# A change to a kernel

A Trainium2 kernel in Tile for eight cores. Each change is traced through the code before it is run; then its result is given, and at the end why.

## The inputs

From the reference program:

~~~python
D_MODEL = 1024
BATCH = 1
SEQ = 256
DEPTH = 2
HY_WIDTH = 512
HY_SHORT = 3
HY_BANDS = 16
HY_EMB = 1 + 2 * HY_BANDS
HY_FILT = 64
HY_TARGET = 1e-2
HY_FAST_PCT = 0.3
HY_SLOW_PCT = 1.5
S5_WIDTH = 512
S5_GROUP = 16
S5_GROUPS = S5_WIDTH // S5_GROUP
S5_STATE = 64
SSD_WIDTH = 1024
SSD_HEADDIM = 64
SSD_HEADS = SSD_WIDTH // SSD_HEADDIM
SSD_GROUPS = 2
SSD_STATE = 128
SSD_CONV = 5
SSD_CHUNK = 128
FFN_HIDDEN = 2816
FFN_CONV = 3
N_BRANCH = 3
EPS = 1e-6
HY_IN = 3 * HY_WIDTH
SSD_BC = SSD_GROUPS * SSD_STATE
SSD_XBC = SSD_WIDTH + 2 * SSD_BC
GATE_COLS = N_BRANCH * D_MODEL
IN_COLS = HY_IN + S5_WIDTH + SSD_WIDTH + SSD_XBC + 2 * SSD_HEADS + GATE_COLS
IN_SPLITS = (HY_IN,
             HY_IN + S5_WIDTH,
             HY_IN + S5_WIDTH + SSD_WIDTH,
             HY_IN + S5_WIDTH + SSD_WIDTH + SSD_XBC,
             HY_IN + S5_WIDTH + SSD_WIDTH + SSD_XBC + 2 * SSD_HEADS)
kernel_name = 'hybrid_hyena_s5_ssd_encoder'
_first_inputs = setup_float32
~~~

The reference program's inputs, by name, type and shape, before any split over the cores:

~~~text
x: bfloat16 [1, 256, 1024]
norm_mix: bfloat16 [2, 1024]
w_in: bfloat16 [2, 1024, 7712]
hy_short_w: bfloat16 [2, 3, 1536]
hy_short_b: bfloat16 [2, 1536]
hy_w1: bfloat16 [2, 33, 64]
hy_b1: bfloat16 [2, 64]
hy_freq: bfloat16 [2, 2, 64]
hy_w2: bfloat16 [2, 64, 64]
hy_b2: bfloat16 [2, 64]
hy_w3: bfloat16 [2, 64, 1024]
hy_decay: bfloat16 [2, 1024]
hy_bias: bfloat16 [2, 512]
s5_a_re: bfloat16 [2, 2, 32, 64]
s5_a_im: bfloat16 [2, 2, 32, 64]
s5_log_dt: bfloat16 [2, 2, 32]
s5_b_re: bfloat16 [2, 2, 32, 64, 16]
s5_b_im: bfloat16 [2, 2, 32, 64, 16]
s5_c_re: bfloat16 [2, 2, 32, 16, 64]
s5_c_im: bfloat16 [2, 2, 32, 16, 64]
s5_d: bfloat16 [2, 512]
s5_w_glu: bfloat16 [2, 512, 512]
s5_b_glu: bfloat16 [2, 512]
ssd_conv_w: bfloat16 [2, 5, 1536]
ssd_conv_b: bfloat16 [2, 1536]
ssd_a_log: bfloat16 [2, 2, 16]
ssd_dt_bias: bfloat16 [2, 2, 16]
ssd_d: bfloat16 [2, 16]
ssd_norm: bfloat16 [2, 1024]
p_a: bfloat16 [2, 512, 1024]
p_b: bfloat16 [2, 512, 1024]
p_c: bfloat16 [2, 1024, 1024]
w_out: bfloat16 [2, 1024, 1024]
norm_ffn: bfloat16 [2, 1024]
ffn_up: bfloat16 [2, 1024, 5632]
ffn_conv_w: bfloat16 [2, 3, 5632]
ffn_conv_b: bfloat16 [2, 5632]
ffn_down: bfloat16 [2, 2816, 1024]
norm_final: bfloat16 [1024]
~~~

## The kernel

This version passes the check below. Parts that the changes do not touch are left out, as marked.

~~~python
import math
import ml_dtypes
import numpy as np
import concourse.bass as bass
from concourse import mybir
BF = mybir.dt.bfloat16
F32 = mybir.dt.float32
A = mybir.AluOpType
AF = mybir.ActivationFunctionType
AX = mybir.AxisListType
RG = [list(range(8))]
ALL = ("core_a", "core_b", "hbm")
# ... lines 13 to 67 left out
def kernel(tc, ins, outs):
    nc = tc.nc
    V, S, G, PE, SP = nc.vector, nc.scalar, nc.gpsimd, nc.tensor, nc.sync
    pid = SP.partition_id()
    grp = pid // 4
    GD = G
    pg = G.partition_id()
    gg = pg // 4
    out = outs[0]
    sb = tc.sbuf_pool(name="sb", bufs=1)
    pp = tc.psum_pool(name="pp", bufs=5)
    zp = tc.psum_pool(name="zp", bufs=2)
    wp = tc.psum_pool(name="wp", bufs=1)
    with sb as pool, pp as psp, zp as zpool, wp as wpool, tc.manual_schedule():
        def st(shape, dt, name, tag=None, bufs=None):
            kw = {}
# ... lines 84 to 90 stand in the diff
        def warm(n):
            for _ in range(n):
                PE.matmul(wps[:], wsrc[:, 0:128], wsrc[:], start=True, stop=True)
        def pst(name, dt=F32):
            return psp.tile([128, 512 if dt == F32 else 1024], dt, name=name, tag="ps")
        def zst(name):
            return zpool.tile([128, 512], F32, name=name, tag="zz")
        def tt(o, a, b, op=A.mult, eng=None):
            return (eng or V).tensor_tensor(out=o, in0=a, in1=b, op=op)
        def ttg(o, a, b, op=A.mult):
            G.tensor_tensor(out=o, in0=a, in1=b, op=op)
        def ts(o, a, s1, op0=A.mult, s2=None, op1=None, eng=None):
            if op1 is None:
                (eng or V).tensor_scalar(out=o, in0=a, scalar1=s1, scalar2=None, op0=op0)
            else:
                (eng or V).tensor_scalar(out=o, in0=a, scalar1=s1, scalar2=s2, op0=op0, op1=op1)
        def stt(o, a, s, b, op0=A.mult, op1=A.add):
            V.scalar_tensor_tensor(out=o, in0=a, scalar=s, in1=b, op0=op0, op1=op1)
        def act(o, i, f, **k):
            return S.activation(o, i, f, **k)
# ... lines 111 to 126 left out
            def close(self):
                self.cm.__exit__(None, None, None)
        PM = "R (a b) f -> S (R a) b f"
        PLAIN = "R p f -> S p R f"
# ... lines 131 to 138 stand in the diff
        W = {}
        def gated(d, after):
            if after is not None:
                tc.add_manual_dep(d.ins, after.ins.name, mybir.DependencyInfo(mybir.DependencyClass.Sync, mybir.DependencyReason.DATA),
                                  reason="a weight load behind the exchange that it would delay")
        def load_win(l, what, after=None):
            src = ins["w_in"][l].rearrange("(p b) n -> p b n", b=8)
            cols = lambda w, c, n, base: SP.dma_start(out=w[:, :, c:c + n], in_=src[:, :, bass.ds(base, n)])
            if what in ("B", "C", "x", "z"):
                if ("ssd", l) not in W:
                    W["ssd", l] = st([128, 8, 512], BF, f"wssd{l}")
                c, base = {"B": (0, 4096 + grp * 128), "C": (128, 4352 + grp * 128),
                           "x": (256, 3072 + pid * 128), "z": (384, 2048 + pid * 128)}[what]
                d = cols(W["ssd", l], c, 128, base)
            elif what in ("vu", "xx"):
                if ("hs", l) not in W:
                    W["hs", l] = st([128, 8, 256], BF, f"whs{l}")
                w = W["hs", l]
# ... lines 157 to 162 left out
            elif what == "dt":
                wd = st([128, 8, 4], BF, f"wdt{l}")
                d = SP.dma_start(out=wd[:].rearrange("p b (d h) -> p b d h", d=2),
                             in_=src[:, :, 4608:4640].rearrange("p b (d h) -> p b d h", d=2)[:, :, :, bass.ds(pid * 2, 2)])
                W["dt", l] = wd
            elif what == "gate":
                w = st([128, 8, 384], BF, f"wg{l}")
                d = [cols(w, j * 128, 128, 4640 + 1024 * j + pid * 128) for j in range(3)][0]
                W["gate", l] = w
            gated(d, after)
        GATE = []
        def load_merge(l, after=None):
# ... lines 175 to 188 left out
        def load_ffn(l):
# ... lines 190 to 200 left out
        cw, cb = ins["ssd_conv_w"], ins["ssd_conv_b"]
# ... lines 202 to 219 left out
        are = st([128, 8], BF, "are")
        aim = st([128, 8], BF, "aim")
        ldt = st([128, 8], BF, "ldt")
# ... lines 223 to 228 left out
        V.memset(bexp[:], 0.0)
        dtb = st([128, 2, 4], BF, "dtb")
        alog = st([128, 2, 4], BF, "alog")
        zt = st([33, 256], F32, "zt")
        SP.dma_start(out=nm0[:], in_=ins["norm_mix"][0].rearrange("(p b) -> p b", b=8))
        ldv = ins["s5_log_dt"].rearrange("l d (q g) -> g (l d q)", g=2)
        for g in range(2):
            SP.dma_start(out=ldt[g * 64:(g + 1) * 64, :], in_=ldv[g].partition_broadcast(64))
        SP.dma_start(out=c32[:], in_=nc.inline_tensor(ca32, name="c_id32")[:])
        SP.dma_start(out=are[:], in_=ins["s5_a_re"].rearrange("l d (q g) n -> (g n) (l d q)", g=2))
        SP.dma_start(out=aim[:], in_=ins["s5_a_im"].rearrange("l d (q g) n -> (g n) (l d q)", g=2))
        load_win(0, "vu")
        for ri, nm in enumerate(("s5_b_re", "s5_b_im")):
            bv = ins[nm].rearrange("l d (q g) n c -> g n (l d q) c", g=2)
            for g in range(2):
                SP.dma_start(out=bexp[g * 64:(g + 1) * 64, ri, :, g * 16:(g + 1) * 16], in_=bv[g])
# ... lines 245 to 250 stand in the diff
            vrow(SP, "cw" + nm, 10, [(lj(cw[:, :, bass.ds(off, 128)]), 0, 128)])
            vrow(SP, "cb" + nm, 2, [(cb[:, bass.ds(off, 128)], 0, 128)])
        vrow(SP, "hw2", 6, [(lj(hw[:, :, bass.ds(1024 + pid * 64, 64)]), 0, 64)])
        vrow(SP, "hb2", 2, [(hb[:, bass.ds(1024 + pid * 64, 64)], 0, 64)])
        load_win(0, "B")
        vrow(SP, "hw1", 6, [(lj(hw[:, :, bass.ds(512 + pid * 64, 64)]), 0, 64), (lj(hw[:, :, bass.ds(pid * 64, 64)]), 64, 64)])
        vrow(SP, "hb1", 2, [(hb[:, bass.ds(512 + pid * 64, 64)], 0, 64), (hb[:, bass.ds(pid * 64, 64)], 64, 64)])
        load_win(0, "C")
        ssd_rows("B", 1024 + grp * 128)
        ssd_rows("C", 1280 + grp * 128)
        load_win(0, "x")
# ... lines 262 to 268 left out
        GD.dma_start(out=hdec[:], in_=ins["hy_decay"].rearrange("l (d c) -> l d c", d=2)[:, :, bass.ds(pg * 64, 64)].partition_broadcast(128))
# ... lines 270 to 275 left out
        GD.dma_start(out=w3b[:], in_=ins["hy_w3"].rearrange("l k (d c) -> (l k) d c", d=2)[:, :, bass.ds(pg * 64, 64)])
        for ri, nm in enumerate(("s5_c_re", "s5_c_im")):
            GD.dma_start(out=c2[:, ri], in_=ins[nm].rearrange("l d g c n -> (g c) (l d) n"))
        newvec("vecB")
        vrow(GD, "ds", 2, [(ins["s5_d"][:, :], 64, 64)])
        vrow(GD, "hbias", 2, [(ins["hy_bias"][:, :], 0, 64)])
        vrow(GD, "dx", 2, [(ins["ssd_d"][:, :].unsqueeze(2).to_broadcast([2, 2, 64]), 0, 128)])
        vrow(GD, "snorm", 2, [(ins["ssd_norm"][:, bass.ds(pg * 128, 128)], 0, 128)])
        dft = st([128, 2048], BF, "dft")
        SP.dma_start(out=dft[:], in_=nc.inline_tensor(cd, name="c_dft")[:])
# ... lines 286 to 291 left out
        SP.dma_start(out=xown[:], in_=ins["x"][0].rearrange("(b p) d -> p b d", p=128)[:, :, bass.ds(pid * 128, 128)])
        vrow(SP, "nmix", 2, [(ins["norm_mix"][:, bass.ds(pid * 128, 128)], 0, 128)])
        vrow(SP, "nffn", 2, [(ins["norm_ffn"][:, bass.ds(pid * 128, 128)], 0, 128)])
        fw, fb = ins["ffn_conv_w"], ins["ffn_conv_b"]
        FT = ((0, 8), (8, 8), (16, 6))
        for hf in range(2):
            fws = lj(fw[:, :, bass.ds(hf * 2816 + pid * 352, 352)])
            fbs = fb[:, bass.ds(hf * 2816 + pid * 352, 352)]
            for i, (o, nb) in enumerate(FT):
                vrow(SP, f"fw{hf}{i}", 6, [(fws[:, o * 16:(o + nb) * 16], 0, 16 * nb)])
                vrow(SP, f"fb{hf}{i}", 2, [(fbs[:, o * 16:(o + nb) * 16], 0, 16 * nb)])
        bgl = st([128, 2, 4], BF, "bgl")
        SP.dma_start(out=bgl[:], in_=ins["s5_b_glu"].rearrange("l (p b) -> p l b", b=4))
        nfin = st([128, 128], BF, "nfin")
        SP.dma_start(out=nfin[:], in_=ins["norm_final"][:].partition_broadcast(128))
        load_ffn(0)
        onesf = st([128, 1], BF, "onesf")
        V.memset(onesf[:], 1.0)
        mhalf = st([128, 2], F32, "mhalf")
        V.memset(mhalf[:], -0.5)
        epsc = st([128, 1], F32, "epsc")
        V.memset(epsc[:], EPS)
        ones8 = st([8, 128], F32, "ones8")
        V.memset(ones8[:], 1.0)
        halfpi = st([128, 1], F32, "halfpi")
        V.memset(halfpi[:], math.pi / 2)
        sqj = st([128, 1024], BF, "sqj", tag="s5p2")
        ss0 = st([128, 2], F32, "ss0")
        rs0 = st([128, 2], F32, "rs0")
        S.preload_act_table_set("natural_log_exp_and_others")
        P8 = lambda nm: st([128, 8], F32, "p8_" + nm)
        dt8, x8, mag8 = P8("dt"), P8("x"), P8("mag")
# ... lines 324 to 330 stand in the diff
        for k in range(4):
            pt = pst("xt", BF)
            for j in range(2):
                for b in range(2):
                    PE.transpose(pt[:, j * 256 + b * 128:j * 256 + (b + 1) * 128],
# ... lines 336 to 343 stand in the diff
        act(mag8[:], x8[:], AF.Exp)
        tt(th8[:], aim[:], dt8[:])
        ts(th8[:], th8[:], 1.0 / TWO_PI)
        ts(k8[:], th8[:], MAGIC, A.add)
        stt(th8[:], k8[:], -MAGIC, th8[:], A.add, A.subtract)
        ts(th8[:], th8[:], -1.0)
# ... lines 350 to 353 left out
        def transpose_vec(i):
            v, n = vecs[i]
            pt = pst("vt", BF)
            PE.transpose(pt[:, 0:n], v[0:n, :], ident[0:n, 0:n])
            act(vT[i][:, 0:n], pt[:, 0:n], AF.Copy)
# ... lines 359 to 362 left out
        def diag(name, l, key, idx, eng):
            d = st([128, 128], BF, f"dg_{name}_{l}", tag=(f"dg_{name}" if name[0] == "f" else None))
            if eng is S:
                act(d[:], ident, AF.Copy, scale=vcol(key, idx))
            else:
                ts(d[:], ident, vcol(key, idx), eng=eng)
            D[name, l] = d
        def diags(l, what, eng):
            if what == "mix":
                for nm in ("B", "C", "x"):
                    for j in range(5):
                        diag(f"{nm}{j}", l, "cw" + nm, 5 * l + j, eng)
# ... lines 375 to 404 left out
        def s5_params_a():
            ts(em8[:], tm8[:], -1.0, A.mult, 1.0, A.add)
            V.reciprocal(em8[:], em8[:])
            tt(em8[:], em8[:], tm8[:])
            ts(em8[:], em8[:], 2.0)
            ts(msk8[:], x8[:], 1.0, A.is_gt)
            ts(e2[:], mag8[:], 3e38, A.min, -1.0, A.add)
            tt(e2[:], e2[:], em8[:], A.subtract)
            tt(e2[:], e2[:], msk8[:])
            tt(em8[:], em8[:], e2[:], A.add)
        def s5_params_b():
# ... lines 416 to 418 left out
            V.reciprocal(den8[:], den8[:])
# ... lines 420 to 431 left out
        def s5_cst():
            for k in range(2):
                ts(cst[:, :, :, k * 64:(k + 1) * 64], c2[:], parity[:, k:k + 1], eng=G)
        def s5_bt(l):
# ... lines 436 to 442 left out
            V.tensor_copy(bt[64:128, :], pt[64:128, 0:512])
            BT[l] = bt
        def s5_cw(l):
            pt = pst("ct", BF)
            for ri in range(2):
# ... lines 448 to 454 stand in the diff
            tt(mm[1][:], ci, fib)
            tt(mm[2][:], cr, fib)
            tt(mm[3][:], ci, frb)
            tt(cw_[:, 0], mm[0][:], mm[1][:], A.subtract)
            tt(cw_[:, 1], mm[1][:], mm[0][:], A.subtract)
            stt(cw_[:, 2], mm[2][:], -1.0, mm[3][:], A.mult, A.subtract)
# ... lines 461 to 465 left out
        def s5_turn_a(l, dr, turn, kk):
            for i in (2 * dr, 2 * dr + 1):
                ts(turn[:, i, :], (iota_f if i < 2 else iota_b), th8[:, l * 4 + i:l * 4 + i + 1])
        def s5_turn_b(l, dr, turn, kk):
            w = slice(2 * dr, 2 * dr + 2)
            ts(kk[:, w], turn[:, w], MAGIC, A.add)
# ... lines 472 to 505 left out
        def filter_a():
            p1 = pst("hf")
# ... lines 508 to 510 left out
        def filter_b(h1):
            p2 = pst("hf")
            for l in range(2):
                o = slice(l * 64, (l + 1) * 64)
                PE.matmul(p2[o, 0:256], w2f[o, :], h1[o, :], start=True, stop=True)
            return sin_layer(p2[:, 0:256], 1, st([128, 256], F32, "hf2"))
        def filter_c(l, h2):
            hk = st([128, 2, 128], F32, "hk")
            hab = st([128, 2, 128], BF, "hab")
            p3 = pst("hf")
            for b in range(2):
                PE.matmul(p3[:, b * 128:(b + 1) * 128], h2[l * 64:(l + 1) * 64, b * 128:(b + 1) * 128], w3f[l * 64:(l + 1) * 64, :], start=True, stop=True)
            for b in range(2):
                tt(hk[:, b, :], p3[:, b * 128:(b + 1) * 128], hdl[l, b][:])
            act(hab[:].rearrange("p b c -> p (b c)"), hk[:].rearrange("p b c -> p (b c)"), AF.Abs)
            return hk, hab
        def filter_d(l, hk, hab):
# ... lines 528 to 541 left out
        def filter_e(l):
# ... lines 543 to 556 left out
        bgf = st([128, 2, 4], F32, "bgf")
# ... lines 558 to 573 left out
        def rstd_rows(es):
# ... lines 575 to 578 left out
            GATE[:] = [act(o[:], o[:], AF.Exp, scale=-0.5)]
            return o
        def bcast(rr):
            ps = pst("rb")
            for j in range(2):
                PE.matmul(ps[:, j * 128:(j + 1) * 128], rr[:, j:j + 1].to_broadcast([128, 128]), ident32, start=True, stop=True)
            o = st([128, 256], F32, "rbc", bufs=2)
            V.tensor_copy(o[:], ps[:, 0:256])
            return o
        def ssq_rows(sq, o):
            ps = pst("ssq")
            PE.matmul(ps[0:1, 0:256], onesf[:], sq[:], start=True, stop=True)
            V.tensor_copy(o[:], ps[0:1, 0:256])
        def proj(w, c0, m, hh):
            ps = pst("proj")
            for b in range(8):
                PE.matmul(ps[0:m, 0:256], w[:, b, c0:c0 + m], hh[:, b, :], start=b == 0, stop=b == 7)
            return ps
        def padded(ps, m, pad, name, rb, bufs=1):
            t = st([128, 256 + 2 * pad], BF, name, bufs=bufs)
            V.memset(t[0:m, 0:pad], 0.0)
            V.memset(t[0:m, 256 + pad:256 + 2 * pad], 0.0)
            GATE[:] = [V.tensor_tensor(out=t[0:m, pad:pad + 256], in0=ps[0:m, 0:256], in1=rb[0:m, :], op=A.mult)]
            return t
        def dconv(t, names, l, m):
            ps = pst("conv")
            n = len(names)
            for j, nm in enumerate(names):
                PE.matmul(ps[0:m, 0:256], D[nm, l][0:m, 0:m], t[0:m, j:j + 256], start=j == 0, stop=j == n - 1)
            return ps
        hf = {}
        xres0 = st([128, 256], F32, "xres", tag="xres", bufs=2)
# ... lines 611 to 617 stand in the diff
            esq = st([8, 1, 256], F32, "esqc")
            R = {}
            XX = st([128, 2, 4, 256], BF, "X")
            X = [XX[:, 0], XX[:, 1]]
# ... lines 622 to 630 left out
            def dt_proj():
                R["pdt"] = pst("pdt")
                for b in range(2):
                    for k in range(8):
                        PE.matmul(R["pdt"][:, b * 4:(b + 1) * 4], h[:, k, b * 128:(b + 1) * 128], wdt[:, k, :], start=k == 0, stop=k == 7)
            def dt_raw():
                for b in range(2):
                    stt(zz[:, b, :], R["pdt"][:, b * 4:(b + 1) * 4], rr[:, b:b + 1], dtb[:, l, :], A.mult, A.add)
            zf = zz[:].rearrange("p b j -> p (b j)")
            def softplus_act():
                R["na"] = na = st([128, 8], F32, "dna")
                act(na[:], zf, AF.Abs)
                act(na[:], na[:], AF.Exp, scale=-1.0)
                act(na[:], na[:], AF.Ln, bias=1.0)
            def softplus():
                na = R["na"]
                stt(dtv[:].rearrange("p b j -> p (b j)"), zf, 0.0, na[:], A.max, A.add)
                stt(abf[:], dtv[:], -1.0, ea[:, l:l + 1, :].to_broadcast([128, 2, 4]), A.mult, A.mult)
            def cumsums():
                pn = pst("ncs")
                def acc(o, terms):
                    for i, (a_, b_) in enumerate(terms):
                        PE.matmul(o, a_, b_, start=i == 0, stop=i == len(terms) - 1)
                acc(pn[:, 0:2], [(triu, abf[:, 0, 0:2])])
                acc(pn[:, 2:4], [(tril, abf[:, 0, 2:4]), (ones, abf[:, 1, 2:4])])
                acc(pn[:, 4:6], [(ones, abf[:, 0, 0:2]), (triu, abf[:, 1, 0:2])])
                acc(pn[:, 6:8], [(tril, abf[:, 1, 2:4])])
                ts(ncs[:], pn[:, 0:8], -1.0)
            def decays():
                E = [st([128, 768], BF, f"E{hh}") for hh in range(2)]
# ... lines 661 to 685 left out
            def s5_in(dr):
                for q in range(2):
                    ps = pst("bu")
                    pr = slice(64 + 32 * q, 96 + 32 * q)
                    for ri in range(2):
                        PE.matmul(ps[:, ri * 256:(ri + 1) * 256], BT[l][pr, (dr * 2 + ri) * 128:(dr * 2 + ri + 1) * 128],
                                  R["t2"][pr, 1:257], start=True, stop=True)
                    act(XX[:, :, dr * 2 + q, :], ps[:].rearrange("p (a b) -> p a b", a=2), AF.Copy)
            def s5_prods(dr):
                tcos, tsin = TAB[l]
                w = slice(dr * 2, dr * 2 + 2)
                tt(pa[0][:, w], X[0][:, w], tcos[:, w])
                tt(pa[1][:, w], X[1][:, w], tsin[:, w])
                tt(pa[2][:, w], X[1][:, w], tcos[:, w])
                tt(pa[3][:, w], X[0][:, w], tsin[:, w])
            def s5_add(dr, im):
                w = slice(dr * 2, dr * 2 + 2)
                fl = lambda t: t[:, w].rearrange("p a b -> p (a b)")
                ps = zst("zi" if im else "zr")
                PE.matmul(ps[:], ident, fl(pa[2 * im]), start=True, stop=False)
                PE.matmul(ps[:], nident if im else ident, fl(pa[2 * im + 1]), start=False, stop=True)
                R["z", dr, im] = ps
            def s5_scan(dr, im):
                src, dst = R["z", dr, im], (zi if im else zr)
                for q in range(2):
                    i = dr * 2 + q
                    m_ = mag8[:, l * 4 + i:l * 4 + i + 1].to_broadcast([128, 256])
# ... lines 713 to 717 left out
            def s5_post(dr):
                tcos, tsin = TAB[l]
                if dr == 0:
                    R["qa"] = [st([128, 4, 256], BF, f"s5q{i}", tag=f"s5p{i}") for i in range(4)]
                qa = R["qa"]
                w = slice(dr * 2, dr * 2 + 2)
                tt(qa[0][:, w], zr[:, w], tcos[:, w])
                tt(qa[1][:, w], zi[:, w], tsin[:, w])
                tt(qa[2][:, w], zr[:, w], tsin[:, w])
                tt(qa[3][:, w], zi[:, w], tcos[:, w])
            def s5_out(dr):
                if dr == 0:
                    R["pu"] = [zst(f"s5y{q}") for q in range(2)]
                    for q in range(2):
                        PE.matmul(R["pu"][q][32 * q:32 * q + 32, 0:256], D["ds", l][64:128, 64 + 32 * q:96 + 32 * q], R["t2"][64:128, 1:257], start=True, stop=False)
                for j, ci in ((0, 0), (1, 1), (2, 2), (3, 2)):
                    for q in range(2):
                        PE.matmul(R["pu"][q][32 * q:32 * q + 32, 0:256], CW[l][:, ci, dr * 2 + q, :], R["qa"][j][:, dr * 2 + q, :], start=False,
                                  stop=(dr == 1 and j == 3))
            def send_g():
                for q in range(2):
                    act(msgg[32 * q:32 * q + 32, :], R["pu"][q][32 * q:32 * q + 32, 0:256], AF.Gelu_apprx_tanh)
                E1.send(eg[:], msgg[0:64, :], PM, dict(a=16, b=4))
            def hy_convs():
                c2_ = pst("conv")
                for j in range(3):
                    PE.matmul(c2_[0:64, 0:256], D[f"h2{j}", l][0:64, 0:64], R["t2"][0:64, j:j + 256], start=j == 0, stop=j == 2)
                c1 = dconv(R["t1"], [f"h1{j}" for j in range(3)], l, 128)
                R["hv"], R["hx"] = st([64, 256], BF, "hv"), st([128, 256], BF, "hx")
                act(R["hv"][:], c2_[0:64, 0:256], AF.Identity, bias=vcol("hb2", l)[0:64])
                act(R["hx"][:], c1[:, 0:256], AF.Identity, bias=vcol("hb1", l))
            def hy_spectrum():
                s_ = st([64, 256], BF, "hs")
# ... lines 751 to 758 left out
                    for fb_ in range(2):
                        o = (ri * 2 + fb_) * 64
                        for b in range(2):
                            PE.matmul(pS[:, o:o + 64], mat[:, b, fb_ * 128:(fb_ + 1) * 128], sT[:, b, :], start=b == 0, stop=b == 1)
# ... lines 763 to 774 stand in the diff
                    PE.matmul(pY[64:128, 0:256], q1[:, i * 64:(i + 1) * 64], icos[:, i % 2, :], start=False, stop=False)
                for i in range(4):
                    PE.matmul(pY[64:128, 0:256], q2[:, i * 64:(i + 1) * 64], isin[:, i % 2, :], start=False, stop=i == 3)
                R["pY"] = pY
            def send_ya():
                tt(msg[64:128, :], R["pY"][64:128, 0:256], R["hx"][64:128, :])
                E1.send(eya[:], msg[64:128, :], PM, dict(a=16, b=4))
            def ssd_conv(nm):
                c = dconv(R["t" + nm], [f"{nm}{j}" for j in range(5)], l, 128)
                R["s" + nm] = st([128, 256], BF, "s" + nm.upper())
                act(R["s" + nm][:], c[:, 0:256], AF.Silu, bias=vcol("cb" + nm, l))
            def ssd_scores():
                pg = pst("G")
                for b in range(2):
                    PE.matmul(pg[:, b * 256:(b + 1) * 256], R["sB"][:, b * 128:(b + 1) * 128], R["sC"][:], start=True, stop=True)
                R["gs"] = st([128, 512], BF, "gs")
                act(R["gs"][:], pg[:], AF.Copy)
            def ssd_xd():
                px = pst("xT", BF)
                for b in range(2):
                    PE.transpose(px[:, b * 128:(b + 1) * 128], R["sx"][:, b * 128:(b + 1) * 128], ident)
                R["xd"] = []
                for dr in range(2):
                    x_ = st([128, 4, 64], BF, f"xd{dr}")
# ... lines 799 to 810 stand in the diff
                act(t_[:], p[:, 0:256], AF.Copy)
                ttg(t_[:], t_[:], rb[:])
                return t_
            def ssd_z():
                R["zs"] = scaled(proj(wssd, 384, 128, h), "zs")
            def ssd_z_silu():
                R["sz"] = st([128, 256], F32, "sz")
                act(R["sz"][:], R["zs"][:], AF.Silu)
            def gates():
                R["gt"] = [scaled(proj(wg, i * 128, 128, h), f"gt{i}") for i in range(3)]
# ... lines 821 to 827 stand in the diff
                    o = slice(hh * 64, (hh + 1) * 64)
                    M = R["M", hh]
                    PE.matmul(py[o, 0:256], D["dx", l][:, o], R["sx"][:], start=True, stop=False)
                    PE.matmul(py[o, 0:128], xd[1][:, hh, :], M[:, 512:640], start=False, stop=False)
# ... lines 832 to 837 stand in the diff
                act(msgc[:], yz[:], AF.Copy, scale=vcol("snorm", l))
# ... lines 839 to 856 stand in the diff
                for k in range(4):
                    PE.matmul(pg[:, 0:256], W["glu", l][:, k, :].rearrange("p (q e) -> p q e", e=4)[:, :, b], eg[:, k, :], start=k == 0, stop=k == 3)
                th = st([128, 256], BF, f"gth{b}")
                act(th[:], pg[:, 0:256], AF.Tanh, scale=0.5, bias=bgf[:, l, b:b + 1])
                R["th", b] = th
            def glu_mult(b):
                stt(yb[:, b, :], R["th", b][:], 1.0, eg[:, b, :], A.add, A.mult)
            def pad(nm, w, c0, p):
# ... lines 865 to 878 stand in the diff
                s5_in(0)
                s5_turn_a(0, 1, *turns0)
                s5_turn_b(0, 1, *turns0)
                ts(tm8[:], x8[:], 1.0, A.min, 0.5, A.mult)
                hf["a"] = filter_a()
# ... lines 884 to 961 stand in the diff
                ts(wh[:, 0:1], vcol("nffn", 0), 0.5)
                ts(wh[:, 1:2], vcol("nffn", 1), 0.5)
                pt = pst("xt", BF)
# ... lines 965 to 1024 stand in the diff
            xw = st([128, 256], F32, "xw")
            S.preload_act_table_set("natural_log_exp_and_others")
            pA = pst("mA")
            for b in range(4):
# ... lines 1029 to 1032 left out
            pB = pst("mB")
            for b in range(4):
                PE.matmul(pB[:, 0:256], wb[:, b, :], yb[:, b, :], start=b == 0, stop=b == 3)
            pC = pst("mC")
            for b in range(8):
                PE.matmul(pC[:, 0:256], wc[:, b, :], eyc[:, b, :], start=b == 0, stop=b == 7)
            mB = st([128, 256], F32, "mB", tag="zs2")
            stt(mB[:], gt[1][:], 1.0, pB[:, 0:256], A.add, A.mult)
            stt(mA[:], mB[:], 0.5, mA[:], A.mult, A.add)
            gc = st([128, 256], F32, "gc", tag="sz")
            mC = st([128, 256], F32, "mC", tag="yz")
            stt(gc[:], gt[2][:], 1.0, prb[:], A.add, A.mult)
            tt(mC[:], pC[:, 0:256], gc[:])
            mm_ = st([128, 256], BF, "mm")
            GATE[:] = [tt(mm_[:], mC[:], mA[:], A.add)]
# ... lines 1048 to 1050 left out
            warm(WARM[0])
# ... lines 1052 to 1060 left out
        def norm_exchange(xn, ms, cols, nwarm, fill=None):
            warm(nwarm[0])
            sq = st([128, 256], BF, "sqx")
# ... lines 1064 to 1072 left out
            rb = rstd_rows(es)
            rr = rstd_cols(es) if cols else None
            return ex, rr, rb
        def ffn(l, xn, hn, rb, fills=()):
# ... lines 1077 to 1096 left out
            def gate(i, cv, sg):
# ... lines 1098 to 1134 left out
        def final(xn, ea_):
# ... lines 1136 to 1164 left out
            for tb in range(2):
                o = st([128, 8, 128], BF, f"fo{tb}", tag=f"s5p{tb}")
                k = 8 if tb == 0 else 5
                ts(o[:, 0:k], ef[:, 0:k, tb * 128:(tb + 1) * 128], rr[:, tb:tb + 1])
                if k < 8:
                    act(o[:, k:8], ef[:, k:8, tb * 128:(tb + 1) * 128], AF.Copy, scale=rr[:, tb:tb + 1])
                SP.dma_start(out=ov[:, tb, :], in_=o[:].rearrange("p r c -> p (r c)"))
        def ffn_diags(l):
            for hf_, eng in ((0, V), (1, S)):
                for i in range(3):
                    for j in range(3):
                        diag(f"f{hf_}{i}{j}", l, f"fw{hf_}{i}", 3 * l + j, eng)
        def fill_em0():
            load_win(1, "B", GATE[0])
            load_win(1, "C")
            ffn_diags(0)
        def fill_ex0():
            hf["k"] = filter_c(1, hf["h2"])
            for nm in ("B", "C"):
                for j in range(5):
                    diag(f"{nm}{j}", 1, "cw" + nm, 5 + j, G)
            for j in range(3):
                diag(f"h1{j}", 1, "hw1", 3 + j, V)
                diag(f"h2{j}", 1, "hw2", 3 + j, V)
            for j in range(5):
                diag(f"x{j}", 1, "cwx", 5 + j, V)
        def fill_act0():
            s5_tables(1, *turns1)
            s5_bt(1)
            filter_e(1)
            for nm in ("dx", "ds", "hbias"):
                diag(nm, 1, nm, 1, V)
            s5_cw(1)
        r = mixers(0, h, rs0, None)
        xn, ms = merge(0, xres0, *r, fill_em0)
# ... lines 1200 to 1206 stand in the diff
        ea_ = ffn(0, xn, hn, rb, (lambda: s5_turn_a(1, 0, *turns1), lambda: s5_turn_b(1, 0, *turns1),
                                  lambda: filter_d(1, *hf["k"]),
                                  lambda: s5_turn_a(1, 1, *turns1), lambda: s5_turn_b(1, 1, *turns1)))
        fill_act0()
        xres, ms = ffn_out(0, xn, xw, ea_)
        S.preload_act_table_set("natural_log_exp_and_others")
        h, rr, rb = norm_exchange(xres, ms, True, WARM[3])
        r = mixers(1, h, rr, rb)
        xn, ms = merge(1, xres, *r, lambda: ffn_diags(1))
        hn, rr, rb = norm_exchange(xn, ms, False, WARM[1])
        ea_ = ffn(1, xn, hn, rb)
        final(xn, ea_)
~~~

## The check

Each version is built for the chip and then run in the instruction-level simulator with its race detector on. The run must end, and the outputs must be finite and agree with the reference within bounds. A version can fail by a data race, a semaphore race, a deadlock, NaN or inf, wrong values, a read of memory that it has not written, or a refusal by the build. The simulator fills memory that was never written with NaN and refuses most reads of bytes that still belong to an earlier tile. Tile gives a tile its slot at its first write; tiles of one tag take their slots in the order in which the code first writes them, while other ready work may be reordered; a deadlock over slots is found when the kernel is built. The race detector takes semaphore waits and drains, with what follows from them, as order. Queue order serves between TensorE's matmuls and transposes, except in the row-tile case below; on another engine it does not order a compute instruction's write after an earlier compute instruction's read, whatever the distance. It also counts as data races, when nothing orders them, two engines on one PSUM bank and 32-partition quadrant, reads included; two matmuls from different row tiles of one tiling mode into one bank and quadrant; and two Pool instructions in which different Q7 cores both read or both write the same 16 partitions, the cores being counted from each operand's start partition. A wait on an engine's compute instruction covers its earlier compute instructions. Most reads of SBUF or PSUM bytes last written under another tensor's name are refused, padding included.

## Change 1, to the kernel above

~~~diff
--- before.py
+++ after.py
@@ -84,7 +84,7 @@
             if bufs is not None:
                 kw["bufs"] = bufs
             return pool.tile(shape, dt, name=name, tag=tag or name, **kw)
-        WARM = [4, (4, 4), 6, (4, 4), 8]
+        WARM = [4, (4, 4), 6, (5, 5), 8]
         wsrc = st([128, 512], BF, "wsrc")
         V.memset(wsrc[:], 0.0)
         wps = wpool.tile([128, 512], F32, name="wps")
@@ -131,8 +131,9 @@
         ca, cd = _consts_bf()
         cbf = st([128, 896], BF, "cbf")
         xin = st([128, 2, 1024], BF, "xin", tag="turn")
+        c_bf = nc.inline_tensor(ca, name="c_bf")
+        SP.dma_start(out=cbf[:, 0:128], in_=c_bf[:, 0:128])
         SP.dma_start(out=xin[:], in_=ins["x"][0].rearrange("(b p) d -> p b d", p=128))
-        SP.dma_start(out=cbf[:], in_=nc.inline_tensor(ca, name="c_bf")[:])
         ident, triu, ones, tril = (cbf[:, i * 128:(i + 1) * 128] for i in range(4))
         triu_ones, ones_tril = cbf[:, 128:384], cbf[:, 256:512]
         neg_l, neg_u, nident = cbf[:, 512:640], cbf[:, 640:768], cbf[:, 768:896]
@@ -245,6 +246,7 @@
         SP.dma_start(out=dtb[:].rearrange("p l j -> p (l j)"), in_=ins["ssd_dt_bias"].rearrange("l d h -> (l d h)").partition_broadcast(128))
         SP.dma_start(out=alog[:].rearrange("p l j -> p (l j)"), in_=ins["ssd_a_log"].rearrange("l d h -> (l d h)").partition_broadcast(128))
         load_win(0, "dt")
+        SP.dma_start(out=cbf[:, 128:896], in_=c_bf[:, 128:896])
         SP.dma_start(out=zt[:], in_=nc.inline_tensor(cz, name="c_zt")[:])
         load_win(0, "xx")
         def ssd_rows(nm, off):
@@ -324,7 +326,9 @@
         th8, k8 = P8("th"), P8("k")
         den8, dd8 = P8("den"), P8("dd")
         ea = st([128, 2, 4], F32, "ea")
-        act(sqj[:], xin[:, 0, :], AF.Square, accum_out=ss0[:, 0:1])
+        for b in range(2):
+            act(sqj[:], xin[:, b, :], AF.Square, accum_out=ss0[:, b:b + 1])
+        act(dt8[:], ldt[:], AF.Exp)
         nm0f = st([128, 8], F32, "nm0f")
         V.tensor_copy(nm0f[:], nm0[:])
         h = st([128, 8, 256], BF, "ex")
@@ -336,8 +340,6 @@
                                  xin[:, b, :].rearrange("p (d e) -> p d e", e=8)[:, :, 2 * k + j], ident)
             ts(h[:, 2 * k, :], pt[:, 0:256], nm0f[:, 2 * k:2 * k + 1])
             act(h[:, 2 * k + 1, :], pt[:, 256:512], AF.Copy, scale=nm0f[:, 2 * k + 1:2 * k + 2])
-        act(dt8[:], ldt[:], AF.Exp)
-        act(sqj[:], xin[:, 1, :], AF.Square, accum_out=ss0[:, 1:2])
         act(rs0[:], ss0[:], AF.Ln, scale=1.0 / 1024, bias=epsc[:])
         act(rs0[:], rs0[:], AF.Exp, scale=-0.5)
         tt(x8[:], are[:], dt8[:])
@@ -448,7 +450,7 @@
                 for dr in range(2):
                     PE.transpose(pt[:, (ri * 2 + dr) * 64:(ri * 2 + dr) * 64 + 64], cst[:, ri, l * 2 + dr, :], ident[0:64, 0:64])
             cw_ = st([128, 3, 4, 32], BF, f"CW{l}")
-            mm = [st([128, 4, 32], F32, f"cwm{i}", tag=("sB", "sC", "sX", "q1")[i]) for i in range(4)]
+            mm = [st([128, 4, 32], F32, f"cwm{i}", tag=("hang", "zs2", "yz", "y2")[i]) for i in range(4)]
             cr, ci = (pt[:, i * 128:(i + 1) * 128].rearrange("p (a b) -> p a b", a=4) for i in range(2))
             frb, fib = (f_[:, l * 4:(l + 1) * 4].unsqueeze(2).to_broadcast([128, 4, 32]) for f_ in (fr8, fi8))
             tt(mm[0][:], cr, frb)
@@ -611,7 +613,7 @@
         wh = st([128, 2], F32, "wh")
         def mixers(l, h, rr, rb):
             first = l == 0
-            wssd, whs, wg, wdt = (W[k, l] for k in ("ssd", "hs", "gate", "dt"))
+            wssd, whs, wg, wdt = (W.get((k, l)) for k in ("ssd", "hs", "gate", "dt"))
             eg = st([128, 4, 256], BF, "eg")
             eya = st([128, 4, 256], BF, "eya")
             eyc = st([128, 8, 256], BF, "eyc")
@@ -763,12 +765,15 @@
                 ssb = st([128, 256], BF, "specs")
                 act(ssb[:], pS[:, 0:256], AF.Copy)
                 R["s"], R["S"] = s_, ssb
-            def hy_products():
+            def hy_q():
                 k1, k2 = KS[l]
                 q1 = st([128, 256], BF, "q1")
                 q2 = st([128, 256], BF, "q2")
                 tt(q1[:], R["S"][:], k1[:])
                 tt(q2[:], R["S"][:], k2[:])
+                R["q"] = q1, q2
+            def hy_mm():
+                q1, q2 = R["q"]
                 pY = pst("hy")
                 PE.matmul(pY[64:128, 0:256], D["hbias", l][0:64, 0:64], R["s"][:], start=True, stop=False)
                 for i in range(4):
@@ -799,12 +804,12 @@
                     tt(x_[:].rearrange("p (b h) c -> p b h c", b=2), px[:, 0:256].rearrange("p (b h c) -> p b h c", b=2, h=2),
                        dtv[:, :, dr * 2:dr * 2 + 2].unsqueeze(3).to_broadcast([128, 2, 2, 64]))
                     R["xd"].append(x_)
-            def ssd_m(E, hh):
+            def ssd_m(E, hh, eng=G):
                 gs = R["gs"]
                 m_ = st([128, 768], BF, f"M{hh}")
-                ttg(m_[:, 0:512], E[hh][:, 0:512], gs[:])
-                ttg(m_[:, 512:768].rearrange("p (a c) -> p a c", a=2), E[hh][:, 512:768].rearrange("p (a c) -> p a c", a=2),
-                    gs[:].rearrange("p (a c) -> p a c", c=128)[:, 0:4:3, :])
+                tt(m_[:, 0:512], E[hh][:, 0:512], gs[:], eng=eng)
+                tt(m_[:, 512:768].rearrange("p (a c) -> p a c", a=2), E[hh][:, 512:768].rearrange("p (a c) -> p a c", a=2),
+                   gs[:].rearrange("p (a c) -> p a c", c=128)[:, 0:4:3, :], eng=eng)
                 R["M", hh] = m_
             def scaled(p, name):
                 t_ = st([128, 256], F32, name)
@@ -821,7 +826,7 @@
             def gate_tanhs():
                 for t_ in R["gt"]:
                     act(t_[:], t_[:], AF.Tanh, scale=0.5)
-            def send_yc():
+            def y_mm():
                 py = pst("y")
                 xd = R["xd"]
                 for hh in range(2):
@@ -832,6 +837,9 @@
                     PE.matmul(py[o, 128:256], xd[0][:, 2 + hh, :], M[:, 640:768], start=False, stop=False)
                     PE.matmul(py[o, 0:256], xd[0][:, hh, :], M[:, 0:256], start=False, stop=False)
                     PE.matmul(py[o, 0:256], xd[1][:, 2 + hh, :], M[:, 256:512], start=False, stop=True)
+                R["py"] = py
+            def send_yc():
+                py = R["py"]
                 msgc = st([128, 256], BF, "msgc", bufs=2)
                 yz = st([128, 256], F32, "yz")
                 tt(yz[:], py[:, 0:256], R["sz"][:])
@@ -839,18 +847,15 @@
                 E1.send(eyc[:], msgc[:], PM, dict(a=16, b=8))
                 sq = st([128, 256], BF, "sqc")
                 act(sq[:], yz[:], AF.Square)
+                R["sq"] = sq
+            def send_ssq():
+                sq = R["sq"]
                 sqm = st([1, 256], F32, "sqcm", bufs=2)
-                glu_mm(0)
-                glu_mm(1)
                 ps = pst("ssq")
                 PE.matmul(ps[0:1, 0:256], onesf[:], sq[:], start=True, stop=True)
                 GATE[:] = [V.tensor_copy(sqm[:], ps[0:1, 0:256])]
                 E1.send(esq[:], sqm[:], PM, dict(a=1, b=1))
                 E1.close()
-                glu_mm(2)
-                glu_mm(3)
-                for b in range(4):
-                    glu_mult(b)
             yb = st([128, 4, 256], BF, "yb", tag="turnk")
             def glu_mm(b):
                 pg = pst("glu")
@@ -865,14 +870,13 @@
                 R["t" + nm] = padded(proj(w, c0, 128, h), 128, p, {"1": "padh1", "2": "padh2"}.get(nm, "pad" + nm), rb)
             E1 = Exchange([eg[:], eya[:], eyc[:], esq[:]])
             if first:
-                warm(2)
+                warm(5)
+                rb = bcast(rs0)
                 p2 = proj(whs, 128, 128, h)
-                rb = bcast(rs0)
                 R["t2"] = padded(p2, 128, 1, "padh2", rb)
                 S.preload_act_table_set("silu_and_others")
+                warm(2)
                 s5_bt(0)
-                dt_proj()
-                warm(2)
                 filter_params()
                 s5_cst()
                 s5_tables(0, *turns0, drs=(0,))
@@ -884,78 +888,138 @@
                 s5_tables(0, *turns0, drs=(1,))
                 s5_in(1)
                 s5_prods(0)
+                dt_proj()
                 p1 = proj(whs, 0, 128, h)
-                pB = proj(wssd, 0, 128, h)
                 s5_add(0, 0)
                 s5_add(0, 1)
+                pB = proj(wssd, 0, 128, h)
                 h1 = hf["a"]()
                 s5_sins()
+                s5_prods(1)
+                R["t1"] = padded(p1, 128, 1, "padh1", rb)
+                s5_scan(0, 0)
+                s5_scan(0, 1)
+                hf["b"] = filter_b(h1)
+                pC = proj(wssd, 128, 128, h)
                 dt_raw()
-                R["t1"] = padded(p1, 128, 1, "padh1", rb)
-                s5_prods(1)
+                s5_add(1, 0)
+                s5_add(1, 1)
                 transpose_vec(0)
                 transpose_vec(1)
-                hf["b"] = filter_b(h1)
+                R["tB"] = padded(pB, 128, 2, "padB", rb)
+                s5_scan(1, 0)
+                s5_scan(1, 1)
+                px = proj(wssd, 256, 128, h)
+                for nm in ("B", "C"):
+                    for j in range(5):
+                        diag(f"{nm}{j}", 0, "cw" + nm, j, G)
+                for j in range(3):
+                    diag(f"h1{j}", 0, "hw1", j, S)
+                    diag(f"h2{j}", 0, "hw2", j, S)
+                h2 = hf["b"]()
+                hf["h2"] = h2
+                for j in range(5):
+                    diag(f"x{j}", 0, "cwx", j, S)
+                R["tC"] = padded(pC, 128, 2, "padC", rb)
+                R["tx"] = padded(px, 128, 2, "padx", rb)
+                hy_convs()
+                s5_post(0)
+                s5_post(1)
+                ssd_conv("x")
+                ssd_conv("B")
+                ssd_conv("C")
+                ssd_z()
+                hf["k"] = filter_c(0, h2)
+                ssd_scores()
+                hy_spectrum()
+                gates()
+                ssd_z_silu()
+                S.preload_act_table_set("natural_log_exp_and_others")
+                act(ea[:], alog[:], AF.Exp)
+                softplus_act()
+                s5_params_a()
+                s5_params_b()
+                softplus()
+                cumsums()
+                s5_cw(0)
+                diag("ds", 0, "ds", 0, V)
+                E = decays()
+                s5_out(0)
+                s5_out(1)
+                filter_d(0, *hf["k"])
+                ssd_m(E, 0)
+                ssd_m(E, 1, V)
+                filter_e(0)
+                for nm in ("dx", "hbias"):
+                    diag(nm, 0, nm, 0, V)
+                S.preload_act_table_set("gelu_apprx_tanh_and_others")
+                send_g()
+                transpose_vec(2)
+                ts(bgf[:], bgl[:], 0.5)
+            else:
+                p2 = proj(whs, 128, 128, h)
+                dt_proj()
+                R["t2"] = padded(p2, 128, 1, "padh2", rb)
+                load_win(1, "gate", GATE[0])
+                wg = W["gate", 1]
+                load_merge(1)
+                load_ffn(1)
+                s5_in(0)
+                s5_in(1)
+                dt_raw()
+                p1 = proj(whs, 0, 128, h)
+                softplus_act()
+                s5_prods(0)
+                s5_add(0, 0)
+                s5_add(0, 1)
+                s5_prods(1)
+                softplus()
+                pB = proj(wssd, 0, 128, h)
+                cumsums()
                 pC = proj(wssd, 128, 128, h)
                 s5_scan(0, 0)
                 s5_scan(0, 1)
+                E = decays()
                 s5_add(1, 0)
                 s5_add(1, 1)
+                R["t1"] = padded(p1, 128, 1, "padh1", rb)
                 R["tB"] = padded(pB, 128, 2, "padB", rb)
-                for j in range(3):
-                    diag(f"h1{j}", 0, "hw1", j, V)
-                    diag(f"h2{j}", 0, "hw2", j, V)
-                for nm in ("B", "C"):
-                    for j in range(5):
-                        diag(f"{nm}{j}", 0, "cw" + nm, j, G)
-                for j in range(5):
-                    diag(f"x{j}", 0, "cwx", j, S)
+                S.preload_act_table_set("silu_and_others")
+                s5_scan(1, 0)
                 px = proj(wssd, 256, 128, h)
+                R["tC"] = padded(pC, 128, 2, "padC", rb)
+                s5_scan(1, 1)
                 hy_convs()
-                s5_scan(1, 0)
-                s5_scan(1, 1)
-                R["tC"] = padded(pC, 128, 2, "padC", rb)
-                s5_params_a()
-                h2 = hf["b"]()
-                hf["h2"] = h2
-                ssd_z()
-                s5_params_b()
-                R["tx"] = padded(px, 128, 2, "padx", rb)
-                s5_cw(0)
-                diag("ds", 0, "ds", 0, V)
                 ssd_conv("B")
                 ssd_conv("C")
-                hf["k"] = filter_c(0, h2)
+                ssd_z()
+                R["tx"] = padded(px, 128, 2, "padx", rb)
+                ssd_scores()
                 s5_post(0)
-                s5_out(0)
+                ssd_conv("x")
                 ssd_z_silu()
-                ssd_conv("x")
-                ssd_scores()
-                S.preload_act_table_set("natural_log_exp_and_others")
-                act(ea[:], alog[:], AF.Exp)
-                softplus_act()
-                softplus()
-                cumsums()
-                s5_post(1)
-                s5_out(1)
-                E = decays()
-                filter_d(0, *hf["k"])
                 ssd_m(E, 0)
                 ssd_m(E, 1)
+                hy_spectrum()
+                s5_out(0)
+                s5_post(1)
+                gates()
+                s5_out(1)
                 S.preload_act_table_set("gelu_apprx_tanh_and_others")
                 send_g()
-                hy_spectrum()
-                filter_e(0)
-                ssd_xd()
-                for nm in ("dx", "hbias"):
-                    diag(nm, 0, nm, 0, V)
-                hy_products()
-                transpose_vec(2)
-                ts(bgf[:], bgl[:], 0.5)
-                send_ya()
-                gates()
-                gate_tanhs()
-                send_yc()
+            gate_tanhs()
+            ssd_xd()
+            hy_q()
+            y_mm()
+            hy_mm()
+            send_yc()
+            send_ya()
+            send_ssq()
+            for b in range(4):
+                glu_mm(b)
+            for b in range(4):
+                glu_mult(b)
+            if first:
                 load_win(1, "vu", GATE[0])
                 load_win(1, "xx")
                 load_win(1, "dt")
@@ -965,60 +1029,6 @@
                 for b in range(2):
                     PE.transpose(pt[:, b * 128:(b + 1) * 128], xown[:, b, :], ident)
                 act(xres0[:], pt[:, 0:256], AF.Copy)
-            else:
-                p2 = proj(whs, 128, 128, h)
-                dt_proj()
-                R["t2"] = padded(p2, 128, 1, "padh2", rb)
-                load_merge(1, GATE[0])
-                load_ffn(1)
-                s5_in(0)
-                p1 = proj(whs, 0, 128, h)
-                s5_in(1)
-                dt_raw()
-                softplus_act()
-                pB = proj(wssd, 0, 128, h)
-                s5_prods(0)
-                s5_add(0, 0)
-                s5_add(0, 1)
-                softplus()
-                s5_prods(1)
-                cumsums()
-                pC = proj(wssd, 128, 128, h)
-                R["t1"] = padded(p1, 128, 1, "padh1", rb)
-                s5_scan(0, 0)
-                s5_scan(0, 1)
-                R["tB"] = padded(pB, 128, 2, "padB", rb)
-                E = decays()
-                S.preload_act_table_set("silu_and_others")
-                s5_add(1, 0)
-                s5_add(1, 1)
-                hy_convs()
-                R["tC"] = padded(pC, 128, 2, "padC", rb)
-                px = proj(wssd, 256, 128, h)
-                s5_scan(1, 0)
-                ssd_conv("B")
-                s5_scan(1, 1)
-                R["tx"] = padded(px, 128, 2, "padx", rb)
-                ssd_conv("C")
-                s5_post(0)
-                ssd_scores()
-                ssd_m(E, 0)
-                ssd_m(E, 1)
-                s5_out(0)
-                ssd_conv("x")
-                ssd_z()
-                s5_post(1)
-                ssd_z_silu()
-                s5_out(1)
-                hy_spectrum()
-                S.preload_act_table_set("gelu_apprx_tanh_and_others")
-                send_g()
-                hy_products()
-                ssd_xd()
-                send_ya()
-                gates()
-                gate_tanhs()
-                send_yc()
             return R["gt"], yb, eya, eyc, esq
         def merge(l, xres, gt, yb, eya, eyc, esq, fill):
             wa, wb, wc, wo = W["pa", l], W["pb", l], W["pc", l], W["wo", l]
@@ -1200,7 +1210,6 @@
         hn, rr, rb = norm_exchange(xn, ms, False, WARM[1], fill_ex0)
         load_win(1, "x", GATE[0])
         load_win(1, "z")
-        load_win(1, "gate")
         xw = st([128, 256], F32, "xw")
         act(xw[:], xn[:], AF.Copy, scale=vcol("nmix", 1))
         turns1 = s5_turn_tiles(1)
~~~

### Trace

1. The hunks, in order.
- `WARM[3]` goes from (4, 4) to (5, 5): more dummy matmuls into `wps`.
- The `cbf` load is split into columns 0:128 (before `xin`) and 128:896 (after `load_win(0, "dt")`).
- Both Square activations and `dt8` move ahead of the transposes.
- `cwm0..3` leave tags sB, sC, sX, q1 for hang, zs2, yz, y2.
- `W.get` replaces `W[...]`.
- `hy_products` becomes `hy_q` and `hy_mm`; `send_yc` becomes `y_mm`, `send_yc`, `send_ssq`.
- `ssd_m` gains an engine argument.
- Both mixer schedules are reordered and share a tail.
- `load_win(1, "gate")` moves into `mixers(1)`.

2. Split constant. `c_bf[:, 0:128]` fills `ident` and `c_bf[:, 128:896]` fills the rest; 128 + 768 = 896 is the whole tile. Is anything past column 128 read before the second DMA stands in the code? Printed readers are `triu`, `tril` and `ones` in `cumsums` and `nident` in `s5_add`, all inside `mixers`. The `xt` transposes read `ident` only. Every byte is written under the name `cbf` before its printed readers.

3. Early activations. `ss0` columns 0 and 1 are both written before `act(rs0[:], ss0[:], AF.Ln ...)`. `dt8` is written before `tt(x8[:], are[:], dt8[:])`. `sqj` is written twice on ScalarE, as it was before, and Tile tracks that overlap. Moving the Square of `xin[:, 1, :]` earlier lets `xin` go sooner.

4. `W.get`. Could `wg` be None when used? In layer 1 it starts None, then `load_win(1, "gate", GATE[0])` and `wg = W["gate", 1]` rebind it. `gates` is a closure over the same variable and runs later. `GATE[0]` there is the write of `t2`, set by `padded` just above. That write needs only `p2` and `rb`, so the SP queue is not held by anything behind it. In layer 0 the old code indexed `W["gate", 0]` directly, so the key exists.

5. PSUM tag "ps", five slots, layer 0. After `s5_in(1)`, `filter_a` no longer holds one. `dt_proj` makes one, `p1` two, `pB` three: pdt, p1, pB. `R["t1"]` drops p1. `filter_b` borrows one, and `pC` brings it to three: pdt, pB, pC. `dt_raw` drops pdt, each `transpose_vec` borrows one slot and returns it through ScalarE, and `tB` drops pB. `px` makes pC, px. `tC` and `tx` empty it before `hy_convs`. The peak is three, and no releasing VectorE instruction waits on a later TensorE tile.

6. PSUM tag "zz", two slots. `s5_add(0, 0/1)` fills both. `s5_scan(0, 0)` and `(0, 1)` precede `s5_add(1, 0)` in both layers, and `s5_scan(1, *)` precede `s5_out(0)`, which takes `pu`. `send_g` frees `pu`. Each waiter's releaser stands earlier in the code.

7. PSUM in layer 1 around `decays`. p1, pB and pC are all held there, because `t1`, `tB` and `tC` now come after; formerly only pC was. Two slots remain. The body of `decays` past the allocation of `E` is left out. If its tiles are consumed by ScalarE as they come, two suffice. A need for three at once would stop it only if VectorE, in front of `t1`, waited for that third tile. The printed lines do not show such a need.

8. SBUF tags of `cwm`. In layer 0, `ssd_conv("x")`, `("B")` and `("C")` now come before `s5_cw(0)`, and `sB`, `sC` and `sX` stay live to `y_mm` or `ssd_scores`. The old tags would have closed a cycle for `sX`. The new ones: `yz` is first used later in `send_yc`, and `zs2` by `mB` in `merge`. For `s5_cw(1)`, called in `fill_act0`, `mB` and `mC` of `merge(0)` are finished. The other users of `hang` and `y2` are left out, so whether one is still live there cannot be read. Each new tile is 512 bytes and the yz slot is already 1024.

9. `s5p` tags. `qa` is first written in `s5_post(0)`; the last readers of `pa` are `s5_add(1, *)`, earlier in the code. In layer 0 `decays` now falls between `s5_post` and `s5_out`, with `qa` live. Does it use an s5p tag? In the old layer 1 it ran while `pa` waited for `s5_add(1, 0)`, which might have locked a one-slot tag already; so that use is perhaps unlikely.

10. Values needed before use, layer 0. `transpose_vec(0)` and `(1)` precede all diags and the biased convolutions. `diag("ds", 0, ...)` and `s5_cw(0)` precede `s5_out(0)`; `s5_params_b` precedes `s5_cw(0)`. `ea` and `softplus` precede `cumsums`. `filter_e(0)` and the hbias diag precede `hy_q` and `hy_mm`; the dx diag precedes `y_mm`. `transpose_vec(2)` and `bgf` precede `send_yc` and `glu_mm`. Nothing is read ahead of its writer.

11. `filter_d(0)` now runs after `hy_spectrum`, with `hs` and `specs` live until `hy_q` and `hy_mm`. Its scratch tags are left out; a shared one would lock. `filter_c` shows only its own `hk` and `hab`.

12. `ssd_m(E, 1, V)`: SBUF bf16 inputs and output, all starting at partition 0, so the quadrant hazard that the Trainium skill gives for two-input VectorE instructions cannot arise. The h1 and h2 diags on ScalarE use `scale=vcol(...)`, the form the x diags already took.

13. Split tail. `R["q"]` is set in `hy_q` and read in `hy_mm`; `R["py"]` and `R["sq"]` likewise precede their readers. py and pY are two banks held together; `send_yc` and `send_ya` release them before `send_ssq` and the four `glu_mm`. No call of `hy_products` remains in print.

14. Exchange order is now g, yc, ya, ssq against the list `[eg, eya, eyc, esq]`. `send` takes its destination explicitly, and all cores run the same order. The class body is left out, so nothing more can be drawn from the list order. `glu_mm` now reads `eg` only after `E1.close()`, as `glu_mm(2)` did.

15. Table sets. Silu runs after the silu preload and before the next one in both layers, `softplus_act` under the log/exp set, Gelu and the Tanh of `gate_tanhs` and `glu_mm` after the gelu preload. The order fits the named sets.

16. Weighing. No printed line yields a fault. The riskiest new access is the reuse of the `cwm` slots, closed for yz and zs2 by `merge(0)` standing before `fill_act0`. Second is the three held banks at layer 1's `decays`, released by `t1`, `tB` and `tC`, whose own inputs are ready. What remains is a slot cycle through left-out tag users. The forecast is a pass, with deadlock as the likeliest failure.

Verdict before the run: it passes the check (chance of passing: 76 in 100).

### Result

The version passed the check.

## Why change 1 passed

A near version deadlocked:

~~~text
concourse.bass_interp.DeadlockException: Deadlock detected!
Tile cwm2_794 (needed by I-798, InstTensorTensor from kernel.py::99) is waiting for a slot of tag 'sX' of pool 'sb' (bufs=1); all of that tag's slots are held by sX_646.
If the tiles on a line above must be live at the same time, raise bufs= for their tag or give some of them another tag.
Core 0, ins I-799, InstTensorTensor from kernel.py::99 deadlocked waiting for instruction I-798, InstTensorTensor from kernel.py::99 to start in instruction I-799
Core 0, ins I-800, InstTensorTensor from kernel.py::99 deadlocked waiting for instruction I-799, InstTensorTensor from kernel.py::99 to start in instruction I-800
[cut]
~~~

From that version to this one:

~~~diff
--- before.py
+++ after.py
@@ -451,5 +451,5 @@
                     PE.transpose(pt[:, (ri * 2 + dr) * 64:(ri * 2 + dr) * 64 + 64], cst[:, ri, l * 2 + dr, :], ident[0:64, 0:64])
             cw_ = st([128, 3, 4, 32], BF, f"CW{l}")
-            mm = [st([128, 4, 32], F32, f"cwm{i}", tag=("sB", "sC", "sX", "q1")[i]) for i in range(4)]
+            mm = [st([128, 4, 32], F32, f"cwm{i}", tag=("hang", "zs2", "yz", "y2")[i]) for i in range(4)]
             cr, ci = (pt[:, i * 128:(i + 1) * 128].rearrange("p (a b) -> p a b", a=4) for i in range(2))
             frb, fib = (f_[:, l * 4:(l + 1) * 4].unsqueeze(2).to_broadcast([128, 4, 32]) for f_ in (fr8, fi8))
~~~

Change 1 puts `ssd_conv("x")` ahead of `s5_cw(0)` in layer 0; in the kernel before it, `s5_cw(0)` came first, so scratch under tag `sX` was finished before `R["sx"]` took that slot.

In the new order `R["sx"]` is still needed by `ssd_xd` and by `PE.matmul(py[o, 0:256], D["dx", l][:, o], R["sx"][:], ...)` in `y_mm`. That matmul group also needs `R["M", 1]`, which `ssd_m(E, 1, V)` writes on VectorE behind the `cwm` products; and `s5_out(0)`, earlier on TensorE, needs `CW[0]`, made from those products. So a `cwm2` in `sX` would wait for a reader that waits for `cwm2`.

The near version kept `("sB", "sC", "sX", "q1")`, and its message says so: `cwm2_794` waits for tag `sX`, held by `sX_646`. It names no wait for `sB` or `sC`, whose printed reader, `ssd_scores`, stands before `s5_cw(0)`.

The passing line uses `("hang", "zs2", "yz", "y2")`. `cwm2` falls on `yz`, first written in the later `send_yc`. Users of `hang` and `y2` are left out; the pass shows that they close no cycle.

The rule comes from the section on the check and from the message: a tile takes its slot at its first write, and `bufs=1` gives one slot. By that section a deadlock over slots is found when the kernel is built, so the near version failed before any of its values could be compared.

On a chip. No chip run of this version is shown, and a pass in the simulator leaves that open.

The trace in hindsight. The forecast was right. Step 8 decided it: it saw the three convolutions ahead of `s5_cw(0)` and said the old tags would lock on `sX`, which is the tag in the near version's message. One line of step 1 is false, without effect on the verdict: not both Square activations move ahead of the transposes. The one on `xin[:, 0, :]` already stood there; only the one on `xin[:, 1, :]` and `dt8` move. The counts of steps 5 to 8 hold on recount: a peak of three of five "ps" slots in the stretch followed, three held at layer 1's `decays`, 512 bytes per `cwm` tile. Steps 7, 8, 9, 11 and 14 rested partly on left-out lines, and step 9 argued from what the old order might have locked. The pass settles the doubts about slots in `decays` and `filter_d`, the `hang` and `y2` tags, and the send order, for the simulator.

To carry over. When a reorder moves a block that borrows other tiles' tags as scratch, list for each borrowed tag the tile now holding it and that tile's last reader. If that reader waits on the block's own result, or, under `tc.manual_schedule()` as here, on later work of the block's engine, a one-slot tag deadlocks.
